# A change to a kernel

A Trainium2 kernel in raw Bass. Each change is traced through the code before it is run; then its result is given, and at the end why.

## The inputs

From the reference program:

~~~python
D_MODEL = 1024
BATCH = 1
SEQ = 256
DEPTH = 2
CTX_LEN = 256
GRID_W = 64
D_MIX = D_MODEL
DIFF_HEADS = 4
DIFF_HEAD_DIM = 32
DIFF_V_DIM = 2 * DIFF_HEAD_DIM
DIFF_WIDTH = DIFF_HEADS * DIFF_V_DIM
HGRN_HEADS = 4
HGRN_K = 128
HGRN_V = 128
HGRN_WIDTH = HGRN_HEADS * HGRN_V
HGRN_CHUNK = 32
SWA_Q_HEADS = 4
SWA_KV_HEADS = 2
SWA_GROUP = SWA_Q_HEADS // SWA_KV_HEADS
SWA_HEAD_DIM = 64
SWA_WIDTH = SWA_Q_HEADS * SWA_HEAD_DIM
WINDOW = 128
Q_BLOCK = 128
D_FF = 2816
N_EXPERTS = 8
TOP_K = 2
ROPE_BASE = 10000.0
NORM_EPS = 1e-6
IN_SIZES = (DIFF_WIDTH,) * 3 + (HGRN_WIDTH,) * 5 + (SWA_WIDTH, SWA_KV_HEADS * SWA_HEAD_DIM, SWA_KV_HEADS * SWA_HEAD_DIM)
D_IN = sum(IN_SIZES)
N_DENSE = (DEPTH + 1) // 2
N_MOE = DEPTH // 2
F32 = jnp.float32
kernel_name = 'hymba_style_diffusion_hybrid_trunk'
_drawn_inputs = setup_inputs
def setup_inputs(seed: int = 0) -> dict:
    key = jax.random.key(seed)
    ks = jax.random.split(key, 24)
    nrm = lambda k, shape, s: jax.random.normal(k, shape, F32) * s
    gain = lambda k, shape: 1.0 + 0.02 * jax.random.normal(k, shape, F32)
    return {
        'x': nrm(ks[0], (BATCH, SEQ, D_MODEL), 1.0),
        'c': nrm(ks[1], (BATCH, D_MODEL), 1.0),
        'ctx': nrm(ks[2], (BATCH, CTX_LEN, D_MODEL), 1.0),
        'c_ctx': nrm(ks[3], (D_MODEL,), 1.0),
        'ada_w': nrm(ks[4], (DEPTH, D_MODEL, 6 * D_MODEL), 0.5 * D_MODEL ** -0.5),
        'ada_b': nrm(ks[5], (DEPTH, 6 * D_MODEL), 0.02),
        'norm_mix_g': gain(ks[6], (DEPTH, D_MODEL)),
        'norm_ffn_g': gain(ks[7], (DEPTH, D_MODEL)),
        'w_in': nrm(ks[8], (DEPTH, D_MODEL, D_IN), D_MODEL ** -0.5),
        'w_out': nrm(ks[9], (DEPTH, D_MIX, D_MODEL), D_MIX ** -0.5),
        'diff_qk_norm_g': gain(ks[10], (DEPTH, 2, DIFF_HEAD_DIM)),
        'diff_lambda': nrm(ks[11], (DEPTH, 4, DIFF_HEAD_DIM), 0.1),
        'diff_subln_g': gain(ks[12], (DEPTH, DIFF_V_DIM)),
        'hgrn_lb_logits': nrm(ks[13], (2, DEPTH, HGRN_WIDTH), 0.5),
        'hgrn_norm_g': gain(ks[14], (DEPTH, HGRN_V)),
        'swa_qk_norm_g': gain(ks[15], (DEPTH, 2, SWA_HEAD_DIM)),
        'swa_sink': nrm(ks[16], (DEPTH, SWA_Q_HEADS), 0.5),
        'ffn_w1': nrm(ks[17], (N_DENSE, D_MODEL, D_FF), D_MODEL ** -0.5),
        'ffn_w3': nrm(ks[18], (N_DENSE, D_MODEL, D_FF), D_MODEL ** -0.5),
        'ffn_w2': nrm(ks[19], (N_DENSE, D_FF, D_MODEL), D_FF ** -0.5),
        'moe_router': nrm(ks[20], (N_MOE, D_MODEL, N_EXPERTS), D_MODEL ** -0.5),
        'moe_w1': nrm(ks[21], (N_MOE, N_EXPERTS, D_MODEL, D_FF), D_MODEL ** -0.5),
        'moe_w3': nrm(ks[22], (N_MOE, N_EXPERTS, D_MODEL, D_FF), D_MODEL ** -0.5),
        'moe_w2': nrm(ks[23], (N_MOE, N_EXPERTS, D_FF, D_MODEL), D_FF ** -0.5),
    }
def setup_inputs(seed=0):
    import zlib
    import numpy as np
    out = dict(_drawn_inputs(seed))
    spreads = {}
    factors = {'norm_mix_g': 6.389,
     'norm_ffn_g': 3.872,
     'diff_qk_norm_g': 8.0,
     'diff_lambda': 2.712,
     'diff_subln_g': 50.52,
     'hgrn_lb_logits': 8.0,
     'hgrn_norm_g': 6.904,
     'swa_qk_norm_g': 8.0,
     'swa_sink': 8.0}
    for name, (base, spread) in spreads.items():
        noise = np.random.default_rng([zlib.crc32(name.encode()), seed]).standard_normal(out[name].shape)
        drawn = base * np.exp(spread * noise) if base else spread * noise
        out[name] = jnp.asarray(drawn.astype(out[name].dtype))
    for name, factor in factors.items():
        out[name] = (out[name] * factor).astype(out[name].dtype)
    return out
~~~

## The kernel

This version passes the check below. Parts that the changes do not touch are left out, as marked.

~~~python
from contextlib import ExitStack
import math
import numpy as np
import concourse.bass as bass
import concourse.mybir as mybir
F32 = mybir.dt.float32
U8 = mybir.dt.uint8
BF16 = mybir.dt.bfloat16
I32 = mybir.dt.int32
ALU = mybir.AluOpType
ACT = mybir.ActivationFunctionType
AX = mybir.AxisListType
P = 128
D = 1024
KC = D // P
NT = 4
# ... lines 17 to 19 left out
D_FF = 2816
FC = D_FF // P
# ... lines 22 to 25 left out
NH = 4
C_AQK, C_AV, C_BQ, C_BI, C_BFF, C_BFB, C_BG, C_C = 0, 512, 768, 1280, 1792, 2304, 2816, 3328
LEVELS = [1, 2, 4, 8, 16, 32, 64]
FT = [(0, 512), (512, 512), (1024, 512), (1536, 512), (2048, 512), (2560, 256)]
# ... lines 30 to 32 left out
K_AT = {k: sum(K_WIDTH[j] for j in range(k)) for k in K_WIDTH}
# ... lines 34 to 82 left out
def trunk(nc, t):
    ctx = ExitStack()
    with ctx:
# ... lines 86 to 88 left out
        def S(name):
            if name not in sems:
                sems[name] = ctx.enter_context(nc.semaphore(name))
            return sems[name]
        X = sb("X", [P, NT, D])
# ... lines 94 to 114 left out
        STAT = sb("STAT", [P, 3, 96])
        PS = ctx.enter_context(nc.psum_tensor("PS", [P, 8, 512], F32))
        def B(i):
            return PS[:, i, :]
# ... lines 119 to 121 left out
        def A(at, *shape):
            n = int(np.prod(shape))
            a = int(at * 256)
            v = ARENA[:, a:a + n]
            names = "abcde"[:len(shape)]
            if len(shape) == 1:
                return v
            return v.rearrange(f"p ({' '.join(names)}) -> p {' '.join(names)}", **dict(zip(names[1:], shape[1:])))
# ... lines 130 to 144 left out
        XN = A(24, NT, D)
        HT = A(0, KC, 512)
        TMP = A(108, NT, 512)
        TMP2 = A(116, NT, 512)
        QKT = A(108, 4, 512)
        CT = A(116, 3, 512)
        AST = A(122, 6, 32, 2)
        EX = A(24, 4, 2, 512)
# ... lines 153 to 158 stand in the diff
        YT = A(24, 2, 512)
        ADAB = [A(124, 512), A(101, 512)]
        MROW = [A(126, 512), A(103, 512)]
        def parts(at, kib, *shape):
            v = ARENA[:, 256 * at:256 * (at + kib)].bitcast(BF16).rearrange(
                "p (h a b) -> p h a b", h=2, b=shape[-1])
            return v[:, 0], v[:, 1]
        ACTH, ACTL = parts(16, 44, FC, 512)
        HTH, HTL = parts(113, 16, KC, 512)
        MTH, MTL = parts(0, 16, KC, 512)
        WSPLIT = [parts(61 + 16 * i, 16, KC, 512) for i in range(2)]
        HSPLIT = [parts(145 + 8 * i, 8, KC // 2, 512) for i in range(2)]
        UT = A(93, 4, 512)
        FTMP = A(61, 8, 512)
        in_layer0 = {
# ... lines 174 to 178 left out
            "o_added": 2 * NT, "out_mm": 2 * NT}
# ... lines 180 to 183 left out
        for step in ("s", "mx", "nb", "exp", "r", "ratio", "p", "pt", "at", "pv", "o"):
            in_layer0["a_" + step] = 2 * NH * NT
        def since(L, name):
            return L * in_layer0[name]
# ... lines 188 to 195 left out
        def rows_of(v):
            return v.rearrange("p k n -> p (k n)").rearrange("p (c n) -> p c n", n=D)
        def item(key, place, pieces, used, split=False, part=lambda v: v):
            loads[place] += 16 * len(pieces)
            it = dict(place=place, full=loads[place], raw=part(RAW_AT[place]),
                      place_free=sorted({free[b] for b in BLOCKS[place] if b in free}),
                      loads=[(ada_view(RAW_AT[place]) if where == "ada" else
# ... lines 203 to 207 left out
            if split:
                kind = "H" if place[0] == "H" else "W"
                users = slot_users[kind]
                hi, lo = (HSPLIT if kind == "H" else WSPLIT)[len(users) % 2]
                it["number"] = len(slot_users["H"]) + len(slot_users["W"]) + 1
                it["hi"], it["lo"] = part(hi), part(lo)
# ... lines 214 to 228 left out
                    ("bi", "N", C_BI, 512, "act"), ("bg", "N", C_BG, 512, "act")):
                for u in (lat if key == "bg" else range(4)):
                    out.append((key, u, kind, c0, w, eng))
            return out
        def ada_view(v):
            return v.rearrange("p k n -> p (k n)").rearrange("p (k n) -> p k n", n=2048)
        def ada_item(L, j, place):
# ... lines 236 to 250 stand in the diff
                    ada_item(0, j, ("R0", "R1", "E0", "E1")[j])
            units = proj_units(L)
            for g, key in enumerate(dict.fromkeys(u[0] for u in units)):
                c0, w = next((u[3], u[4]) for u in units if u[0] == key)
                last = max(i for i, u in enumerate(units) if u[0] == key)
                if key == "c":
                    pieces = [(slice(64 * n, 64 * n + 64), cols(t["w_in"][L], C_C + 64 * h, 64))
                              for n, h in enumerate((0, 2, 1, 3))]
                    pieces.append((slice(256, 512), cols(t["w_in"][L], C_C + 256, 256)))
                else:
                    pieces = [(slice(0, w), cols(t["w_in"][L], c0, w))]
                item((key, L), f"R{g % 2}", pieces, ("proj_mm", since(L, "proj_mm") + last + 1))
                if L == 0:
                    for j in {1: (4, 5, 6, 7), 2: (8, 9), 3: (10, 11)}.get(g, ()):
                        ada_item(0, j, ("E2", "E1")[j % 2])
            n_out = NT if L == 0 else 2
            for h in range(2):
                for half in range(2):
                    item(("out", L, h, half), f"H{half}",
                         [(slice(0, 512), cols(t["w_out"][L], 512 * h, 512)[:, 4 * half:4 * half + 4, :])],
                         ("out_half", 2 * L + h + 1) if half == 0 else ("out_mm", since(L, "out_mm") + n_out * (h + 1)),
                         split=True)
            if L == 0:
                for key in FFN_LOADS:
                    n = key[-1]
                    place = {"w1": "R0", "w3": "R0", "ada": "R1", "w2": f"R{n % 2}"}[key[0]]
                    if key[0] == "ada":
                        ada_item(1, n, place)
                    elif key[0] == "w2":
                        rows = min(4 * P, D_FF - 4 * P * n)
                        src = t["ffn_w2"][0][4 * P * n:4 * P * n + rows, :].rearrange("(c p) n -> p c n", p=P)
                        item(key, place, [(None, src)], ("ffn_y_mm", n + 1), split=True,
                             part=lambda v, r=rows // P: v[:, 0:2 * r, :])
                    else:
                        f0, w = FT[n]
                        item(key, place, [(slice(0, w), cols(t["ffn_" + key[0]][0], f0, w))],
                             ("ffn_u_mm" if key[0] == "w1" else "ffn_v_mm", 4 * n + w // P),
# ... lines 288 to 292 left out
        def act_split(act, key):
# ... lines 294 to 296 left out
            act.activation(it["hi"], raw, ACT.Copy).then_inc(S("split_hi"), 1)
        def dve_split(dve, key):
            it = items[key]
            dve.wait_ge(S("split_hi"), it["number"])
            dve.tensor_tensor(it["lo"], it["raw"], it["hi"], ALU.subtract).then_inc(S("split_lo"), 1)
        def pe_parts(pe, key):
            it = items[key]
            pe.wait_ge(S("split_lo"), it["number"])
            return it["hi"], it["lo"]
        def gate(L, which, r):
            return GATE[:, which, r, :] if L == 0 else GATE[:, 0, 1 - which, :]
        ENG = ("pe", "act", "dve", "pool")
        stage_count = {e: 0 for e in ENG}
        def stage_end(eng, me):
            eng.drain().then_inc(S(f"{me}_stage_done"), 1)
            stage_count[me] += 1
            for other in ENG:
                if other != me:
                    eng.wait_ge(S(f"{other}_stage_done"), stage_count[me])
# ... lines 316 to 321 left out
        def ada_steps(L, i):
            turned = [("turned", 0, 0)]
            if i == 0:
                return turned
            return turned + [("gate", 2 * (i - 1) + half, r) for half in range(2) for r in rng(L)]
# ... lines 327 to 329 left out
        for L in range(DEPTH):
# ... lines 331 to 335 left out
        def pe_ada_mm(pe, L, j):
            i, kk = divmod(j, 4)
            w = ada_view(raw_full(pe, ("ada", L, j)))
            ps = B(ADA_ACC)
            if kk == 0:
                if 3 * L + i >= 1:
                    pe.wait_ge(S("ada_row"), 3 * L + i)
                if (L, i) in ((0, 2), (1, 0)):
                    pe.wait_ge(S("ada_cp"), ada_first[L, i])
            for n in range(2):
                for g in range(4):
                    mm = pe.matmul(ps[32 * g:32 * g + 32, :], SC[:, 2 * kk + n, :], w[:, n, 512 * g:512 * g + 512],
                                   start=kk == 0 and n == 0, stop=False)
            if kk == 3:
                if i == 0:
                    pe.wait_ge(S("adab_loaded"), 16 * (L + 1))
                for g in range(4):
                    at = K_AT[K_E12] + 2 * (4 * i + g)
                    mm = pe.matmul(ps[32 * g:32 * g + 2, :], K[0:12, at:at + 2], ADAB[L][0:12, :], start=False, stop=True)
            mm.then_inc(S("ada_mm"), 1)
        def act_ada_row(act, L, i):
            act.wait_ge(S("ada_mm"), 12 * L + 4 * i + 4)
            if 3 * L + i >= 1:
                act.wait_ge(S("ada_spread"), ada_first[L, i])
            act.activation(MROW[L], B(ADA_ACC), ACT.Copy).then_inc(S("ada_row"), 1)
        def pe_ada_spread(pe, L, i, step):
            kind, g, r = ada_steps(L, i)[step]
            n, b = ada_first[L, i] + step, ada_bank(L, i)
            if step == 0:
                pe.wait_ge(S("ada_row"), 3 * L + i + 1)
            if n >= 1:
                pe.wait_ge(S("ada_cp"), n)
            if kind == "turned":
                for c in range(4):
                    mm = pe.matmul(B(b)[:, 8 * c:8 * c + 8], MROW[L][:, P * c:P * c + P], kc(K_SEL8), start=True, stop=True)
            else:
                rows = slice(32 * g, 32 * g + 2)
                sel = K[rows, K_AT[K_SELT] + P * r:K_AT[K_SELT] + P * r + P]
                mm = pe.matmul(B(b), sel, MROW[L][rows, :], start=True, stop=True)
            mm.then_inc(S("ada_spread"), 1)
        def dve_ada_cp(dve, L, i, step):
            kind, g, r = ada_steps(L, i)[step]
            b = ada_bank(L, i)
            dve.wait_ge(S("ada_spread"), ada_first[L, i] + step + 1)
            if kind == "gate":
                half = g % 2
                dve.tensor_copy(gate(L, i - 1, r)[:, 512 * half:512 * half + 512], B(b)).then_inc(S("ada_cp"), 1)
                return
            src = B(b)[:, 0:32].rearrange("p (c m h r) -> p m h c r", c=4, m=2, h=2)
            for m in {0: (0, 1), 1: (3,), 2: (4,)}[i]:
                ins = dve.tensor_copy(MT[:, L, m, :, :].rearrange("p (h c) r -> p h c r", h=2), src[:, m % 2])
            ins.then_inc(S("ada_cp"), 1)
        def dve_ada_gain(dve, L, m):
            g = {1: GMIX, 4: GFFN}[m]
            dve.wait_ge(S("ada_cp"), ada_first[L, 0 if m == 1 else 2] + 1)
            dve.scalar_tensor_tensor(out=MT[:, L, m, :, :], in0=MT[:, L, m, :, :], scalar=1.0, in1=bc(g[:, L, :], 2, 2),
# ... lines 392 to 407 stand in the diff
            if v == 1:
                act_split(act, SPLIT_ITEMS[0])
            for k in range(1, KC, 2):
                act.wait_ge(S(n + "tp"), KC * v + k + 1)
                for r in sorted({x // 2 for x in tt}):
# ... lines 413 to 420 stand in the diff
                pool.wait_ge(S("filled"), 2)
            pool.tensor_scalar(STAT[:, 1, a:b], STAT[:, 0, a:b], 1.0 / D, EPS, ALU.mult, ALU.add).then_inc(S(n + "ms"), 1)
            pool.wait_ge(S(n + "ms"), v + 1)
            pool.tensor_tensor(STAT[:, 2, a:b], STAT[:, 1, a:b], NEGH[:, 0:b - a], ALU.pow).then_inc(S(n + "rstd"), 1)
        def dve_norm(dve, L, which):
            n, tt, v = "norm_", norm_tiles(L, which), 2 * L + which
# ... lines 427 to 429 left out
            for x in tt:
                dve.tensor_scalar(XN[:, x, :], X[:, x, :], STAT[:, 2, x:x + 1], None, ALU.mult).then_inc(S(n + "xn"), 1)
            if v == 0:
                dve_ada_cp(dve, 0, 0, 0)
                dve_ada_gain(dve, 0, 1)
                dve.wait_ge(S("ada_gained"), 1)
            if v == 1:
                dve_split(dve, SPLIT_ITEMS[0])
            for k in range(0, KC, 2):
                dve.wait_ge(S(n + "tp"), KC * v + k + 1)
                for r in sorted({x // 2 for x in tt}):
                    dve.tensor_scalar(HT[:, k, 256 * r:256 * r + 256], B(k % 4)[:, 256 * r:256 * r + 256],
                                      MT[:, L, 3 * which + 1, k, r:r + 1], MT[:, L, 3 * which, k, r:r + 1],
                                      ALU.mult, ALU.add).then_inc(S(n + "ht_dve"), 1)
        def pe_norm(pe, L, which):
            n, tt, v = "norm_", norm_tiles(L, which), 2 * L + which
            nr = len({x // 2 for x in tt})
            pe.wait_ge(S(n + "xn"), 4 * v + len(tt))
            for k in range(KC):
                if v == 0 and k == 4:
                    pe_ada_spread(pe, 0, 0, 0)
                if k >= 4:
                    pe.wait_ge(S(n + ("ht_act" if k % 2 else "ht_dve")), 8 * v + nr * ((k - 4) // 2 + 1))
                for x in tt:
# ... lines 454 to 457 left out
        def proj_places(L):
            seen = {"act": 0, "dve": 0}
            for n, (key, u, kind, c0, w, eng) in enumerate(proj_units(L)):
# ... lines 461 to 467 left out
        for i, at in ((1, (6, 6, 6, 7, 7)), (2, (16, 16, 17, 17, 18))):
            for step in range(5):
                ADA_IN_PROJ.setdefault(at[step], []).append(("spread", i, step))
        def proj_part(L, key, u, w):
            late = L == DEPTH - 1 and (key == "bq" or key in ("aqk", "c") and u in CTX_TILES)
            return slice(256, 512) if late else slice(0, 512 if key in ("bff", "bfb", "bq") else w)
# ... lines 474 to 507 left out
        def act_proj_one(act, L, n):
            key, u, kind, w, eng, bank, i = list(proj_places(L))[n]
            act.wait_ge(S("proj_mm"), since(L, "proj_mm") + n + 1)
            if key == "bq":
                part = proj_part(L, key, u, w)
                act.activation(Q[:, u, part], B(bank)[:, part], ACT.Silu).then_inc(S("proj_act"), 1)
            elif key in ("bi", "bg"):
                act.activation((V if key == "bi" else G)[:, u, :], B(bank), ACT.Copy).then_inc(S("proj_act"), 1)
# ... lines 516 to 549 left out
        def dve_qk(dve, L):
# ... lines 551 to 557 left out
            dve.tensor_reduce(STAT[:, 0, 0:64], TMP.rearrange("p a (g d) -> p (a g) d", d=32), AX.X, ALU.add).then_inc(S(n + "ss"), 1)
            dve.tensor_reduce(STAT[:, 0, 64:88].rearrange("p (a g) -> p a g", g=6),
                              TMP2[:, :, 0:384].rearrange("p a (g d) -> p a g d", d=64), AX.X, ALU.add).then_inc(S(n + "ss"), 1)
            dve.wait_ge(S(n + "rstd"), since(L, n + "rstd") + 2)
            dve.tensor_tensor(a3, a3, bc(STAT[:, 2, 0:64], 2, 32), ALU.mult).then_inc(S(n + "x"), 1)
            for x in range(NT):
                v = CQKV[:, x, 0:384].rearrange("p (g d) -> p g d", d=64)
                dve.tensor_tensor(v, v, bc(STAT[:, 2, 64 + 6 * x:70 + 6 * x], 2, 64), ALU.mult).then_inc(S(n + "x"), 1)
# ... lines 566 to 574 left out
        def pool_qk(pool, L):
            n = "qk_"
            pool.wait_ge(S(n + "ss"), since(L, n + "ss") + 2)
            pool.tensor_scalar(STAT[:, 1, 0:64], STAT[:, 0, 0:64], 1.0 / 32, EPS, ALU.mult, ALU.add).then_inc(S(n + "ms"), 1)
            pool.tensor_scalar(STAT[:, 1, 64:88], STAT[:, 0, 64:88], 1.0 / 64, EPS, ALU.mult, ALU.add).then_inc(S(n + "ms"), 1)
            pool.wait_ge(S(n + "ms"), since(L, n + "ms") + 2)
            pool.tensor_tensor(STAT[:, 2, 0:64], STAT[:, 1, 0:64], NEGH[:, :], ALU.pow).then_inc(S(n + "rstd"), 1)
            pool.tensor_tensor(STAT[:, 2, 64:88], STAT[:, 1, 64:88], NEGH[:, 0:24], ALU.pow).then_inc(S(n + "rstd"), 1)
            pool.wait_ge(S(n + "gained"), since(L, n + "gained") + 4)
            for x in LAT_TILES:
                for src, dim, g, kcos, ksin in ((AQK[:, x, :], 32, 16, K_C32, K_S32),
# ... lines 586 to 601 left out
                    pool.tensor_tensor(src, TMP[:, x, 0:w], TMP2[:, x, 0:w], ALU.add).then_inc(S(n + "rotated"), 1)
# ... lines 603 to 693 left out
        def pool_levels(pool, L):
# ... lines 695 to 746 left out
        def act_states(act, L):
            n = "s_"
            rows, nt = out_rows(L)
            act.activation(G[:, rows, :], G[:, rows, :], ACT.Silu).then_inc(S(n + "g"), 1)
            for i in range(3):
                for d in range(2):
# ... lines 753 to 755 left out
                    act.activation(KDT[:, d, :, :], B(4 * (i % 2) + d).rearrange("p (h k) -> p h k", k=P),
                                   ACT.Copy).then_inc(S(n + "kd"), 1)
            for j in range(nt):
                act.wait_ge(S(n + "o"), since(L, n + "o") + j + 1)
                for h in range(NH):
                    act.activation(SQJ[:, j, P * h:P * h + P], B(j)[:, P * h:P * h + P], ACT.Square,
                                   accum_out=STAT[:, 0, 48 + NH * j + h:49 + NH * j + h]).then_inc(S(n + "sq"), 1)
        def dve_states(dve, L):
# ... lines 764 to 766 left out
            for i in range(3):
                for d in range(2):
# ... lines 769 to 772 left out
                    for h in range(NH):
# ... lines 774 to 776 left out
                        else:
                            total = TB[d][:, NT * h + x:NT * h + x + 1]
                            dve.scalar_tensor_tensor(out=SST[:, i, d, h, :], in0=SST[:, i - 1, d, h, :], scalar=total,
                                                     in1=ps, op0=ALU.mult, op1=ALU.add).then_inc(S(n + "st"), 1)
# ... lines 781 to 787 left out
        def pool_states(pool, L):
            nt = out_rows(L)[1]
            for n, dim, a, ready in (("dp_", 64, 0, L + 1), ("s_", 128, 48, since(L, "s_sq") + NH * nt)):
                pool.wait_ge(S("dp_ss" if n == "dp_" else "s_sq"), ready)
                b = a + NH * nt
                pool.tensor_scalar(STAT[:, 1, a:b], STAT[:, 0, a:b], 1.0 / dim, EPS, ALU.mult, ALU.add).then_inc(S(n + "ms"), 1)
                pool.wait_ge(S(n + "ms"), L + 1)
                pool.tensor_tensor(STAT[:, 2, a:b], STAT[:, 1, a:b], NEGH[:, 0:b - a], ALU.pow).then_inc(S(n + "rstd"), 1)
# ... lines 796 to 798 left out
        def dve_post(dve, L, step):
# ... lines 800 to 804 left out
            elif step == 1:
                dve.wait_ge(S(n + "sq"), L + 1)
                dve.tensor_reduce(STAT[:, 0, 0:NH * nt].rearrange("p (a g) -> p a g", g=NH),
                                  sq.rearrange("p a (g d) -> p a g d", d=64), AX.X, ALU.add).then_inc(S(n + "ss"), 1)
# ... lines 809 to 812 left out
            elif step == 4:
                dve.wait_ge(S(n + "rstd"), L + 1)
                for j, x in enumerate(tiles(L)):
                    mv = MIXAC[:, x, 0:256].rearrange("p (g d) -> p g d", d=64)
                    dve.tensor_tensor(mv, mv, bc(STAT[:, 2, NH * j:NH * j + NH], 2, 64), ALU.mult).then_inc(S(n + "x"), 1)
# ... lines 818 to 837 left out
        def act_qkt(act, L):
            for b in range(0, 7, 2):
                act.wait_ge(S("t_tp"), since(L, "t_tp") + b + 1)
                act.activation(QKT[:, b, :] if b < 4 else CT[:, b - 4, :], B(b), ACT.Copy).then_inc(S("t_act"), 1)
# ... lines 842 to 848 left out
        def pe_att(pe, L):
# ... lines 850 to 854 left out
            for s in range(len(us) + 3):
# ... lines 856 to 877 left out
                if 2 <= s < len(us) + 2:
                    u = s - 2
                    pe.wait_ge(S(n + "p"), since(L, n + "p") + u + 1)
                    if u >= 1:
                        pe.wait_ge(S(n + "at"), since(L, n + "at") + u)
# ... lines 883 to 885 left out
                if s >= 3:
                    u = s - 3
                    kind, h, x = us[u]
                    pe.wait_ge(S(n + "at"), since(L, n + "at") + u + 1)
# ... lines 890 to 896 left out
        def act_att(act, L):
            n, us = "a_", units(L)
            act_proj_one(act, L, FIRST)
            for s in range(len(us) + 3):
                if s < len(us):
# ... lines 902 to 906 left out
                    if kind == "D":
                        for m in range(2):
                            ins = act.activation(EX[:, s % 4, m, 0:nk], B(2 * (s % 2) + m)[:, 0:nk], ACT.Exp,
                                                 bias=AST[:, 1, s, m:m + 1], scale=32 ** -0.5,
                                                 accum_out=AST[:, 2, s, m:m + 1])
# ... lines 912 to 919 left out
                if 2 <= s < len(us) + 2:
# ... lines 921 to 925 left out
                    act.activation(AT[:, u % 2, 0:nk], B(4)[:, 0:nk], ACT.Copy).then_inc(S(n + "at"), 1)
            act_proj_one(act, L, len(proj_units(L)) - 1)
        def dve_att(dve, L):
            n, us = "a_", units(L)
            for s in range(len(us) + 4):
# ... lines 931 to 937 left out
                if s < len(us):
# ... lines 939 to 947 left out
                    else:
                        dve.tensor_reduce(AST[:, 0, s, 0:1], B(2 * (s % 2))[:, 0:nk], AX.X, ALU.max).then_inc(S(n + "mx"), 1)
# ... lines 950 to 952 left out
                if 1 <= s <= len(us):
# ... lines 954 to 957 left out
                    if kind == "D":
# ... lines 959 to 964 left out
                        dve.scalar_tensor_tensor(out=e, in0=EX[:, u % 4, 1, 0:nk], scalar=AST[:, 5, u, 0:1], in1=e,
                                                 op0=ALU.mult, op1=ALU.add).then_inc(S(n + "p"), 1)
                    else:
                        dve.tensor_tensor(AST[:, 5, u, 0:1], AST[:, 2, u, 0:1], AST[:, 3, u, 0:1], ALU.add).then_inc(S(n + "ratio"), 1)
# ... lines 969 to 977 left out
        def pe_out(pe, L):
# ... lines 979 to 986 left out
            for h in range(2):
                for half in range(2):
                    hi, lo = pe_parts(pe, ("out", L, h, half))
                    for i, x in enumerate(ts):
                        for j in range(KC // 2):
                            k = 4 * half + j
                            for m, (a, b) in enumerate(((MTH, hi), (MTH, lo), (MTL, hi))):
# ... lines 994 to 999 left out
        def act_out(act, L):
            n, a = "o_", P * tiles(L)[0]
            for half in range(2):
                act_split(act, ("out", L, 0, half))
            for k in range(KC):
                act.wait_ge(S(n + "tp"), KC * L + k + 1)
# ... lines 1006 to 1011 stand in the diff
            for half in range(2):
                dve_split(dve, ("out", L, 0, half))
            for k in range(KC):
                dve.wait_ge(S(n + "mt_hi"), KC * L + k + 1)
                dve.tensor_tensor(MTL[:, k, a:], B(k % 4)[:, a:], MTH[:, k, a:],
                                  ALU.subtract).then_inc(S(n + "mt_lo"), 1)
            for half in range(2):
                dve_split(dve, ("out", L, 1, half))
            for h in range(2):
                for j, x in enumerate(ts):
                    i = len(ts) * h + j
                    dve.wait_ge(S("out_mm"), since(L, "out_mm") + i + 1)
                    if i >= 2:
                        dve.wait_ge(S(n + "added"), since(L, n + "added") + i - 1)
                    c = slice(512 * h, 512 * h + 512)
# ... lines 1027 to 1060 stand in the diff
                        for w in (hi, lo):
                            if c == 0 and w is lo:
                                pe.wait_ge(S("split_lo"), number)
                            for k in range(KC):
                                if i == 0 and key[0] == "w1" and w is hi:
                                    pe.wait_ge(S("in_lo"), k + 1)
                                for x in (HTH, HTL) if w is hi else (HTH,):
                                    mm = pe.matmul(B(b0 + i % 3), w[:, k, P * c:P * c + P], x[:, k, :],
# ... lines 1069 to 1135 stand in the diff
        RAW = [A(12 * s, 3 * D) for s in range(NSLOT)]
        WHI = [v.bitcast(BF16).rearrange("p (n two) -> p n two", two=2)[:, :, 1] for v in RAW]
        WLO = [A(96 + 6 * s, 3 * D // 2).bitcast(BF16) for s in range(NSLOT)]
        UA = A(144, 2, HB * SLOTS)
        AEH = UA.bitcast(BF16).rearrange("p a (n two) -> p a n two", two=2)[:, :, :, 1]
        AEL = A(152.5, HB * SLOTS).bitcast(BF16).rearrange("p (a n) -> p a n", a=2)
        HE = A(157, KC * SLOTS).bitcast(BF16).rearrange("p (k h s) -> p k h s", k=KC, h=2)
# ... lines 1143 to 1150 left out
        Y = X[:, 0:2, :]
# ... lines 1152 to 1177 left out
        def dve_route(dve):
# ... lines 1179 to 1186 left out
            for r in range(2):
                then(dve.tensor_reduce(RV[:, r, :], lg, AX.X, ALU.max))
                then(dve.tensor_tensor(RT[:, 1, :, :], lg, bc(RV[:, r, :], 2, 8), ALU.is_equal))
                then(dve.tensor_tensor(RT[:, 2, :, :], RT[:, 1, :, :], rev, ALU.mult))
                then(dve.tensor_reduce(RV[:, 2 + r, :], RT[:, 2, :, :], AX.X, ALU.max))
# ... lines 1192 to 1196 left out
            dve.tensor_tensor(RT[:, 8, :, :], RT[:, 3, :, :], RT[:, 4, :, :], ALU.add).then_inc(S("r_sel"), 1)
# ... lines 1198 to 1223 left out
        def act_route(act):
# ... lines 1225 to 1227 left out
            for j in range(4):
                act.activation(XLH[:, j // 2, 512 * (j % 2):512 * (j % 2) + 512], B(4 + j),
                               ACT.Copy).then_inc(S("r_high"), 1)
# ... lines 1231 to 1288 left out
        def pe_moe(pe):
            def uv_piece(i, q, bank0):
                pe.wait_ge(S("m_lo"), NPIECE * i + q + 1)
                hi, lo = WHI[q % NSLOT], WLO[q % NSLOT]
# ... lines 1293 to 1305 left out
            def y_piece(i, q):
                pe.wait_ge(S("m_lo"), NPIECE * i + q + 1)
                hi, lo = WHI[q % NSLOT], WLO[q % NSLOT]
                c0, c1 = YBLOCKS[q - 16]
                for c in range(c0, c1):
# ... lines 1311 to 1314 left out
                    for h in range(2):
                        at = D * (c - c0) + 512 * h
# ... lines 1317 to 1351 left out
        def act_tokens(act, i):
            for h in range(2):
                act.wait_ge(S("m_gathered"), 2 * i + h + 1)
                act.activation(HEH[:, 4 * h:4 * h + 4, :], B(GBANK + h)[:, 0:4 * SLOTS].rearrange("p (k s) -> p k s", s=SLOTS),
                               ACT.Copy).then_inc(S("m_he_hi"), 1)
        def dve_tokens(dve, i):
            for h in range(2):
                dve.wait_ge(S("m_he_hi"), 2 * i + h + 1)
                dve.tensor_tensor(HEL[:, 4 * h:4 * h + 4, :], B(GBANK + h)[:, 0:4 * SLOTS].rearrange("p (k s) -> p k s", s=SLOTS),
                                  HEH[:, 4 * h:4 * h + 4, :], ALU.subtract).then_inc(S("m_he_lo"), 1)
# ... lines 1362 to 1365 left out
        def act_output(act):
            for h in range(2):
                act.activation(YE[0:SLOTS, 512 * h:512 * h + 512], B(YBANK + h)[0:SLOTS, :], ACT.Copy).then_inc(S("m_ye"), 1)
        def act_silu_u(act, i, half):
            for n, (b0, b1) in enumerate(GROUPS):
                act.wait_ge(S("m_full"), FULL * i + 6 * half + n + 1)
                act.activation(UA[:, half, SLOTS * b0:SLOTS * b1], B(UBANK + n)[:, 0:SLOTS * (b1 - b0)],
                               ACT.Silu).then_inc(S("m_u"), 1)
        def dve_add(dve, x, count):
            for h in range(2):
                dve.wait_ge(S("m_scattered"), count + h + 1)
                v = Y[:, x, 512 * h:512 * h + 512]
                dve.tensor_tensor(v, B(YBANK + h), v, ALU.add).then_inc(S("m_added"), 1)
        def dve_hidden(dve, i, half):
# ... lines 1380 to 1385 left out
            dve.tensor_tensor(AEL[:, half, :], UA[:, half, :], AEH[:, half, :], ALU.subtract).then_inc(S("m_ae_lo"), 1)
# ... lines 1387 to 1398 left out
        def dve_moe(dve):
            def body(i, e):
                for q in range(NPIECE):
                    n = piece_words(q)
                    dve.wait_ge(S(f"m_raw{q % NSLOT}"), 16 * (3 * i + q // NSLOT + 1))
                    dve.tensor_tensor(WLO[q % NSLOT][:, 0:n], RAW[q % NSLOT][:, 0:n], WHI[q % NSLOT][:, 0:n],
                                      ALU.subtract).then_inc(S("m_lo"), 1)
# ... lines 1406 to 1429 left out
        def dve_moe_last(dve):
            for j in range(4):
                v = Y[:, j // 2, 512 * (j % 2):512 * (j % 2) + 512]
                dve.tensor_tensor(v, B(4 + j), v, ALU.add).then_inc(S("y_added"), 1)
            dve.wait_ge(S("y_added"), 4)
        def dve_last(dve):
            dve.tensor_tensor(Y, Y, gate(1, 1, 1).unsqueeze(1).to_broadcast([P, 2, D]), ALU.mult).then_inc(S("y_gated"), 1)
            dve.wait_ge(S("y_gated"), 1)
            dve.tensor_tensor(X[:, 2:4, :], X[:, 2:4, :], Y, ALU.add).then_inc(S("x_done"), 1)
# ... lines 1439 to 1455 left out
        def dve_setup(dve):
# ... lines 1457 to 1472 left out
            dve.tensor_tensor(LBT[:, 2, :, :], l1, LBT[:, 0, :, :], ALU.subtract).then_inc(S("lb_ready"), 1)
# ... lines 1474 to 1496 left out
        def act_silu_c(act):
            act.wait_ge(S("filled"), 1)
            act.wait_ge(S("vecs_copied"), 1)
            act.activation(SC[:, :, 0:2], B(ROWS_BANK)[:, 0:16].rearrange("p (r k) -> p k r", r=2),
                           ACT.Silu).then_inc(S("sc_ready"), 1)
# ... lines 1502 to 1509 left out
        def _(sp):
# ... lines 1511 to 1513 left out
            sp.dma_start(X[:, 0:2, :], t["ctx"][0].rearrange("(a p) n -> p a n", p=P)).then_inc(S("ctx_loaded"), 16)
            sp.dma_start(X[:, 2:4, :], t["x"][0].rearrange("(a p) n -> p a n", p=P)).then_inc(S("x_loaded"), 16)
# ... lines 1516 to 1529 left out
            sp.dma_start(t["out"][0].rearrange("(a p) n -> p a n", p=P), X[:, 2:4, :]).then_inc(S("stored"), 16)
            sp.wait_ge(S("stored"), 16)
        @block.tensor
        def _(pe):
# ... lines 1534 to 1536 left out
            for j in range(4):
                pe_ada_mm(pe, 0, j)
            for L in range(DEPTH):
                for stage in (lambda e, l: pe_norm(e, l, 0), pe_mix, pe_levels, pe_states, pe_out):
                    stage(pe, L)
                    stage_end(pe, "pe")
# ... lines 1543 to 1549 left out
                stage_end(pe, "pe")
            pe_moe_first(pe)
            stage_end(pe, "pe")
            pe_moe(pe)
            stage_end(pe, "pe")
            pe_moe_last(pe)
            stage_end(pe, "pe")
        @block.scalar
        def _(act):
            act_load(act)
            act_silu_c(act)
            for L in range(DEPTH):
                for stage in (lambda e, l: act_norm(e, l, 0), act_mix, None, act_states, act_out):
                    if stage:
                        stage(act, L)
                    stage_end(act, "act")
# ... lines 1566 to 1569 left out
                    act_route(act)
                stage_end(act, "act")
            act_tokens(act, 0)
            stage_end(act, "act")
            act_moe(act)
            stage_end(act, "act")
            stage_end(act, "act")
# ... lines 1577 to 1587 stand in the diff
        @block.vector
        def _(dve):
            dve_fill(dve)
            for L in range(DEPTH):
                dve_norm(dve, L, 0)
                stage_end(dve, "dve")
                dve_mix(dve, L)
                stage_end(dve, "dve")
                dve_levels(dve, L)
                stage_end(dve, "dve")
                dve_states(dve, L)
                stage_end(dve, "dve")
                dve_out(dve, L)
                stage_end(dve, "dve")
# ... lines 1602 to 1606 left out
                stage_end(dve, "dve")
# ... lines 1608 to 1610 left out
            stage_end(dve, "dve")
            dve_moe(dve)
            stage_end(dve, "dve")
            stage_end(dve, "dve")
# ... lines 1615 to 1619 left out
def kernel(**inputs):
# ... lines 1621 to 1629 left out
    t["out"] = nc.dram_tensor("out_x", (1, 256, D), F32, kind="ExternalOutput").ap()
# ... lines 1631 to 1633 left out
~~~

## The check

Each version is built for the chip and then run in the instruction-level simulator with its race detector on. The run must end, and the outputs must be finite and agree with the reference within bounds. A version can fail by a data race, a semaphore race, a deadlock, NaN or inf, wrong values, a read of memory that it has not written, or a refusal by the build. The simulator fills memory that was never written with NaN and refuses most reads of bytes that still belong to an earlier tile.

## Change 1, to the kernel above

~~~diff
--- before.py
+++ after.py
@@ -153,6 +153,7 @@
         AT = A(124, 2, 512)
         SQ = A(124, NT, 256)
         SQJ = A(40, NT, 512)
+        SQX = [A(0, NT, D), A(93, NT, D)]
         LAMV = A(68, DEPTH, 4, 32)
         ROWS = A(57, P)
         MASKF = A(60, len(LEVELS) * P)
@@ -236,15 +237,11 @@
             i, kk = divmod(j, 4)
             src = t["ada_w"][L].rearrange("(k p) n -> p k n", p=P)[:, 2 * kk:2 * kk + 2, 2048 * i:2048 * i + 2048]
             item(("ada", L, j), place, [("ada", src)], ("ada_mm", 12 * L + j + 1))
-        FFN_ITEMS = []
-        for n in range(len(FT)):
-            FFN_ITEMS += [("w1", n), ("ada", 1, 2 * n), ("w3", n), ("ada", 1, 2 * n + 1)]
-        FFN_ITEMS += [("w2", n) for n in range(6)]
-        SPLIT_ITEMS = [key for key in FFN_ITEMS if key[0] != "ada"]
-        FFN_LOADS = [SPLIT_ITEMS[0], ("ada", 1, 0), SPLIT_ITEMS[1]]
-        for j in range(1, 12):
-            FFN_LOADS += [SPLIT_ITEMS[j + 1], ("ada", 1, j)]
-        FFN_LOADS += SPLIT_ITEMS[13:]
+        SPLIT_ITEMS = [(w, n) for n in range(len(FT)) for w in ("w1", "w3")] + [("w2", n) for n in range(6)]
+        ADA_CHUNKS = {40 * (j + 1) // 12: j for j in range(12)}
+        FFN_LOADS = [(4 * (m - 2) + 1, 0, key) for m, key in enumerate(SPLIT_ITEMS)]
+        FFN_LOADS += [(0 if j == 0 else 40 * j // 12, 1, ("ada", 1, j)) for j in range(12)]
+        FFN_LOADS = [key for _, _, key in sorted(FFN_LOADS, key=lambda load: load[:2])]
         for L in range(DEPTH):
             if L == 0:
                 for j in range(4):
@@ -392,16 +389,24 @@
                                      op0=ALU.add, op1=ALU.mult).then_inc(S("ada_gained"), 1)
         def norm_tiles(L, which):
             return list(range(NT)) if which == 0 else list(tiles(L))
+        def act_squares(act, v):
+            L, which = divmod(v, 2)
+            tt = norm_tiles(L, which)
+            for j, x in enumerate(tt):
+                if v == 0 and x % 2 == 0:
+                    act.wait_ge(S("ctx_loaded" if x == 0 else "x_loaded"), 16)
+                if v == 2:
+                    act.wait_ge(S("ffn_added"), 2 * x + 2)
+                if which == 1:
+                    act.wait_ge(S("o_added"), since(L, "o_added") + len(tt) + j + 1)
+                act.activation(SQX[v > 0][:, x, :], X[:, x, :], ACT.Square,
+                               accum_out=STAT[:, 0, x:x + 1]).then_inc(S("norm_ss"), 1)
         def act_norm(act, L, which):
             n, tt, v = "norm_", norm_tiles(L, which), 2 * L + which
             if v == 0:
                 act_setup(act)
-            for x in tt:
-                if v == 0 and x % 2 == 0:
-                    act.wait_ge(S("ctx_loaded" if x == 0 else "x_loaded"), 16)
-                act.activation(A(0, D), X[:, x, :], ACT.Square,
-                               accum_out=STAT[:, 0, x:x + 1]).then_inc(S(n + "ss"), 1)
-                act.wait_ge(S(n + "ss"), 4 * v + tt.index(x) + 1)
+            if v == 0:
+                act_squares(act, 0)
             if v == 0:
                 act_ada_row(act, 0, 0)
                 act.wait_ge(S("ada_gained"), 1)
@@ -413,8 +418,9 @@
                     act.activation(HT[:, k, 256 * r:256 * r + 256], B(k % 4)[:, 256 * r:256 * r + 256], ACT.Identity,
                                    bias=MT[:, L, 3 * which, k, r:r + 1],
                                    scale=MT[:, L, 3 * which + 1, k, r:r + 1]).then_inc(S(n + "ht_act"), 1)
-        def pool_norm(pool, L, which):
-            n, tt, v = "norm_", norm_tiles(L, which), 2 * L + which
+        def pool_norm(pool, v):
+            n, (L, which) = "norm_", divmod(v, 2)
+            tt = norm_tiles(L, which)
             a, b = tt[0], tt[-1] + 1
             pool.wait_ge(S(n + "ss"), 4 * v + len(tt))
             if v == 0:
@@ -1006,6 +1012,7 @@
                 act.activation(MTH[:, k, a:], B(k % 4)[:, a:], ACT.Copy).then_inc(S(n + "mt_hi"), 1)
             for half in range(2):
                 act_split(act, ("out", L, 1, half))
+            act_squares(act, 2 * L + 1)
         def dve_out(dve, L):
             n, ts = "o_", list(tiles(L))
             a = P * ts[0]
@@ -1027,34 +1034,53 @@
                     dve.tensor_tensor(YT[:, i % 2, :], B(i), gate(L, 0, x // 2)[:, c], ALU.mult).then_inc(S(n + "gated"), 1)
                     dve.wait_ge(S(n + "gated"), since(L, n + "gated") + i + 1)
                     dve.tensor_tensor(X[:, x, c], X[:, x, c], YT[:, i % 2, :], ALU.add).then_inc(S(n + "added"), 1)
+        def ffn_chunks(key):
+            m = SPLIT_ITEMS.index(key)
+            return range(4 * m, 4 * m + FT[key[1]][1] // P)
         def pe_ffn(pe):
             pending = []
-            for key in FFN_ITEMS:
-                if key[0] == "ada":
-                    pe_ada_mm(pe, 1, key[2])
-                    if key[2] % 4 == 3:
-                        pending = [(key[2] // 4, step) for step in range(len(ada_steps(1, key[2] // 4)))]
-                elif key[0] == "w2":
+            for key in SPLIT_ITEMS:
+                if key[0] == "w2":
                     if key[1] == 0:
                         for i, step in pending:
                             pe_ada_spread(pe, 1, i, step)
                         pe.wait_ge(S("ada_cp"), ada_end(1, 2))
                     hi, lo = (v.rearrange("p k n -> p (k n)") for v in pe_parts(pe, key))
-                    for c in range(4 * key[1], min(4 * key[1] + 4, FC)):
-                        if c == 0 or c >= 20:
-                            pe.wait_ge(S("ffn_lo"), FC - 2 if c == 0 else c + 1)
+                    cs = range(4 * key[1], min(4 * key[1] + 4, FC))
+                    last = key[1] == 5
+                    def y_block(c, x):
+                        for n, (a, w) in enumerate(((ACTH, hi), (ACTH, lo), (ACTL, hi))):
+                            for h in range(2):
+                                at = D * (c - 4 * key[1]) + 512 * h
+                                mm = pe.matmul(B(2 * x + h), a[:, c, P * x:P * x + P], w[:, at:at + 512],
+                                               start=c == 0 and n == 0, stop=c == FC - 1 and n == 2)
+                        return mm
+                    if last:
+                        pe.wait_ge(S("ffn_lo"), FC)
                         for x in range(NT):
-                            for n, (a, w) in enumerate(((ACTH, hi), (ACTH, lo), (ACTL, hi))):
-                                for h in range(2):
-                                    at = D * (c - 4 * key[1]) + 512 * h
-                                    mm = pe.matmul(B(2 * x + h), a[:, c, P * x:P * x + P], w[:, at:at + 512],
-                                                   start=c == 0 and n == 0, stop=c == FC - 1 and n == 2)
+                            for c in cs:
+                                mm = y_block(c, x)
+                            mm.then_inc(S("ffn_y"), 1)
+                        continue
+                    for c in cs:
+                        if c == 0:
+                            pe.wait_ge(S("ffn_lo"), FC - 2)
+                            pe.wait_ge(S("ffn_act"), FC)
+                        for x in range(NT):
+                            mm = y_block(c, x)
                     mm.then_inc(S("ffn_y_mm"), 1)
                 else:
                     b0, sem, ev = (0, "ffn_u_mm", "ffn_u") if key[0] == "w1" else (3, "ffn_v_mm", "ffn_act")
                     hi, lo, number = items[key]["hi"], items[key]["lo"], items[key]["number"]
                     pe.wait_ge(S("split_hi"), number)
-                    for c in range(FT[key[1]][1] // P):
+                    for c, chunk in enumerate(ffn_chunks(key)):
+                        if chunk in ADA_CHUNKS:
+                            j = ADA_CHUNKS[chunk]
+                            pe_ada_mm(pe, 1, j)
+                            if j % 4 == 3:
+                                pending = [(j // 4, step) for step in range(len(ada_steps(1, j // 4)))]
+                        elif pending:
+                            pe_ada_spread(pe, 1, *pending.pop(0))
                         i = 4 * key[1] + c
                         if i >= 3:
                             pe.wait_ge(S(ev), i - 2)
@@ -1069,67 +1095,73 @@
                                                    start=k == 0 and w is hi and x is HTH,
                                                    stop=k == KC - 1 and w is lo)
                         mm.then_inc(S(sem), 1)
-                        if pending:
-                            i_ada, step = pending.pop(0)
-                            pe_ada_spread(pe, 1, i_ada, step)
         def act_ffn(act):
             for k in range(KC):
                 act.wait_ge(S("norm_ht_act" if k % 2 else "norm_ht_dve"), 8 + 2 * (k // 2 + 1))
                 act.activation(HTH[:, k, :], HT[:, k, :], ACT.Copy).then_inc(S("in_hi"), 1)
-            for key in FFN_ITEMS:
-                if key in SPLIT_ITEMS[:-1]:
+            for key in SPLIT_ITEMS:
+                if key != SPLIT_ITEMS[-1]:
                     act_split(act, SPLIT_ITEMS[SPLIT_ITEMS.index(key) + 1])
-                if key[0] == "ada":
-                    if key[2] % 4 == 3:
-                        act_ada_row(act, 1, key[2] // 4)
-                elif key[0] != "w2":
-                    for i in range(4 * key[1], min(4 * key[1] + 4, FC)):
-                        if key[0] == "w1":
-                            act.wait_ge(S("ffn_u_mm"), i + 1)
-                            if i >= 4:
-                                act.wait_ge(S("ffn_lo"), i - 3)
-                            act.activation(UT[:, i % 4, :], B(i % 3), ACT.Silu).then_inc(S("ffn_u"), 1)
-                        else:
-                            act.wait_ge(S("ffn_act"), i + 1)
-                            act.activation(ACTH[:, i, :], UT[:, i % 4, :], ACT.Copy).then_inc(S("ffn_hi"), 1)
+                if key[0] == "w2":
+                    continue
+                for c, chunk in enumerate(ffn_chunks(key)):
+                    if ADA_CHUNKS.get(chunk, 0) % 4 == 3:
+                        act_ada_row(act, 1, ADA_CHUNKS[chunk] // 4)
+                    i = 4 * key[1] + c
+                    if key[0] == "w1":
+                        act.wait_ge(S("ffn_u_mm"), i + 1)
+                        if i >= 4:
+                            act.wait_ge(S("ffn_lo"), i - 3)
+                        act.activation(UT[:, i % 4, :], B(i % 3), ACT.Silu).then_inc(S("ffn_u"), 1)
+                    else:
+                        act.wait_ge(S("ffn_act"), i + 1)
+                        act.activation(ACTH[:, i, :], UT[:, i % 4, :], ACT.Copy).then_inc(S("ffn_hi"), 1)
+            act_squares(act, 2)
         def dve_ffn(dve):
             for k in range(KC):
                 dve.wait_ge(S("in_hi"), k + 1)
                 dve.tensor_tensor(HTL[:, k, :], HT[:, k, :], HTH[:, k, :], ALU.subtract).then_inc(S("in_lo"), 1)
-            pending = None
-            for key in FFN_ITEMS:
-                if key in SPLIT_ITEMS[:-1]:
+            pending = []
+            for key in SPLIT_ITEMS:
+                if key == ("w2", 0):
+                    for i, step in pending:
+                        dve_ada_cp(dve, 1, i, step)
+                    dve_ada_gain(dve, 1, 4)
+                if key != SPLIT_ITEMS[-1]:
                     dve_split(dve, SPLIT_ITEMS[SPLIT_ITEMS.index(key) + 1])
-                if key[0] == "ada":
-                    if key[2] % 4 == 3:
-                        pending = key[2] // 4
-                else:
-                    if pending is not None:
-                        for step in range(len(ada_steps(1, pending))):
-                            dve_ada_cp(dve, 1, pending, step)
-                        if pending != 1:
-                            dve_ada_gain(dve, 1, 1 if pending == 0 else 4)
-                        pending = None
+                if key[0] == "w2":
+                    continue
+                chunks = ffn_chunks(key)
+                for c, chunk in enumerate(chunks):
+                    if ADA_CHUNKS.get(chunk, 0) % 4 == 3:
+                        j = ADA_CHUNKS[chunk]
+                        pending = [(j // 4, step) for step in range(len(ada_steps(1, j // 4)))]
+                    elif pending and chunk not in ADA_CHUNKS:
+                        i_ada, step = pending.pop(0)
+                        dve_ada_cp(dve, 1, i_ada, step)
+                        if i_ada == 0:
+                            dve_ada_gain(dve, 1, 1)
                     if key[0] == "w3":
-                        chunks = range(4 * key[1], min(4 * key[1] + 4, FC))
-                        for i in chunks:
-                            dve.wait_ge(S("ffn_u"), i + 1)
-                            dve.wait_ge(S("ffn_v_mm"), i + 1)
-                            dve.tensor_tensor(UT[:, i % 4, :], B(3 + i % 3), UT[:, i % 4, :],
-                                              ALU.mult).then_inc(S("ffn_act"), 1)
-                        for i in chunks:
-                            dve.wait_ge(S("ffn_hi"), i + 1)
-                            dve.tensor_tensor(ACTL[:, i, :], UT[:, i % 4, :], ACTH[:, i, :],
-                                              ALU.subtract).then_inc(S("ffn_lo"), 1)
-            dve.wait_ge(S("ffn_y_mm"), 6)
-            for i in range(8):
-                x, h = i // 2, i % 2
-                dve.tensor_tensor(FTMP[:, i, :], B(i), gate(0, 1, x // 2)[:, 512 * h:512 * h + 512],
-                                  ALU.mult).then_inc(S("ffn_gated"), 1)
-            for i in range(8):
-                x, c = i // 2, slice(512 * (i % 2), 512 * (i % 2) + 512)
-                dve.wait_ge(S("ffn_gated"), i + 1)
-                dve.tensor_tensor(X[:, x, c], X[:, x, c], FTMP[:, i, :], ALU.add)
+                        i = 4 * key[1] + c
+                        dve.wait_ge(S("ffn_u"), i + 1)
+                        dve.wait_ge(S("ffn_v_mm"), i + 1)
+                        dve.tensor_tensor(UT[:, i % 4, :], B(3 + i % 3), UT[:, i % 4, :],
+                                          ALU.mult).then_inc(S("ffn_act"), 1)
+                if key[0] == "w3":
+                    for c in range(len(chunks)):
+                        i = 4 * key[1] + c
+                        dve.wait_ge(S("ffn_hi"), i + 1)
+                        dve.tensor_tensor(ACTL[:, i, :], UT[:, i % 4, :], ACTH[:, i, :],
+                                          ALU.subtract).then_inc(S("ffn_lo"), 1)
+            for x in range(NT):
+                dve.wait_ge(S("ffn_y"), x + 1)
+                for h in range(2):
+                    dve.tensor_tensor(FTMP[:, 2 * x + h, :], B(2 * x + h), gate(0, 1, x // 2)[:, 512 * h:512 * h + 512],
+                                      ALU.mult).then_inc(S("ffn_gated"), 1)
+                for h in range(2):
+                    c = slice(512 * h, 512 * h + 512)
+                    dve.wait_ge(S("ffn_gated"), 2 * x + h + 1)
+                    dve.tensor_tensor(X[:, x, c], X[:, x, c], FTMP[:, 2 * x + h, :], ALU.add).then_inc(S("ffn_added"), 1)
         SLOTS = 96
         NPIECE, NSLOT = 24, 8
         HALF, HB = D_FF // 2, FC // 2
@@ -1577,11 +1609,16 @@
         @block.gpsimd
         def _(pool):
             for L in range(DEPTH):
-                for stage in (lambda e, l: pool_norm(e, l, 0), pool_qk, pool_levels, pool_states, None):
-                    if stage:
-                        stage(pool, L)
+                if L == 0:
+                    pool_norm(pool, 0)
+                stage_end(pool, "pool")
+                for stage in (pool_qk, pool_levels, pool_states):
+                    stage(pool, L)
                     stage_end(pool, "pool")
-                pool_norm(pool, L, 1)
+                pool_norm(pool, 2 * L + 1)
+                stage_end(pool, "pool")
+                if L == 0:
+                    pool_norm(pool, 2)
                 stage_end(pool, "pool")
             for _ in range(3):
                 stage_end(pool, "pool")
~~~

### Trace

1. Hunks in order.
- `SQX` adds two junk areas, arena 0..16 KiB and 93..109 KiB.
- `SPLIT_ITEMS`, `ADA_CHUNKS` and `FFN_LOADS` reorder the loads into R0 and R1.
- `act_squares` replaces the squares loop. It writes STAT row 0 and increments `norm_ss`.
- `pool_norm` now takes v.
- `act_out` ends with `act_squares(act, 2 * L + 1)`.
- `pe_ffn` interleaves ada work by chunk, splits the last w2 item by token tile, adds `ffn_y`, and waits on `ffn_act`.
- `act_ffn` and `dve_ffn` follow the same chunks. `ffn_added` is new.
- The gpsimd block moves pool_norm one stage earlier for v=1, 2, 3.

2. Chunk numbering. `ADA_CHUNKS` maps 3,6,10,13,16,20,23,26,30,33,36,40 to j=0..11, all distinct. `ffn_chunks` gives m=0..9 the chunks 0..39, m=10 gives 40,41 and m=11 gives 44,45. Every ada key is met once, and chunks 42 and 43 are not keys. The three engines test the same dictionary. `.get(chunk, 0) % 4 == 3` is false by default and true at 13, 26 and 40 only, which matches the `j % 4 == 3` test on PE.

3. Load order. Split loads have keys 4(m-2)+1: -7,-3,1,5,...,37,41,...,61. Ada loads have 0,3,6,10,13,16,20,23,26,30,33,36. The sorted list begins w1 0, w3 0, ada 0, w1 1, ada 1, w3 1. Can a blocked load hold up one that its own release needs? Ada j follows the use of ada j-1 in R1, at chunk 40j//12, which equals its key. From m=2 to m=12, split load m into R0 follows the split of m-1, at the start of item m-2, chunk 4(m-2). Each load is needed later, at 40(j+1)//12 or at 4(m-1). Middle case: m=8 has key 25, behind ada 7 with key 23. Ada 7 is released at chunk 23 and m=8 is first needed at chunk 28. At the end, w2 0 (key 41) is needed at 44, and w2 1 goes to R1 after ada 11, consumed at 40. No cycle results. The relative order of split items stays SPLIT_ITEMS order, so `number` still matches the order of the splits.

4. Ada handshakes. j=3 at chunk 13: PE runs `pe_ada_mm` before that chunk's product, and ACT reaches `act_ada_row` after `ffn_act` 5, which DVE gave at chunk 12. Chunk 14: PE spreads after `ada_row` 4, DVE copies, then runs the gain. j=7 at 26: ACT copies the row. Chunks 27, 28 and 29 take the steps, if `rng(1)` has one element as `gate(1, ...)` ignoring r suggests. DVE waits at 27 inside w1 3, but PE at 27 needs `ada_row` 5 and `ffn_u` 13, from ACT, and `ada_cp` 12, which DVE gave at chunk 14. ACT at i=12..15 needs `ffn_lo` up to 12, which DVE finished in w3 2. j=8 at 30 waits `ada_row` 5, available since 26. j=11 at 40: steps fall on 41, 44 and 45. With more steps, PE issues the rest at w2 0 and DVE copies them before `dve_split` at w2 0. Both sides progress.

5. Banks in w2. All eight banks become accumulators. Are 0..5 free at c=0? The wait `ffn_lo` 20 does not cover chunks 20 and 21, but `pe.wait_ge(S("ffn_act"), FC)` does: DVE has read the V banks, and each of its products waited for `ffn_u`. The ada banks are covered by `ada_cp` at `ada_end(1, 2)`. The last item waits `ffn_lo` 22 before reading ACTH/ACTL chunks 20 and 21. Items w2 0 to w2 4 use c=0..19 only.

6. Removed count: `ffn_y_mm` now stops at 5, while the item w2 5 still records `ffn_y_mm` 6 as its use. Would anything wait for 6? The W slots alternate. w2 5 is item 17, and later split items are `("out", 1, ...)` in H places, which use the other list. No later W user appears. The raw-place bookkeeping lines are left out, but `raw` and the split halves are separate areas, and the slot release for w2 5 itself asks w2 3, count 4. DVE's old wait for 6 is gone with the diff. The missing increment has no printed consumer.

7. FTMP occupies 61..77 KiB, exactly WSPLIT[0]. DVE writes it after `ffn_y` 1 while PE still runs x=1..3. Item 17 is odd, hence WSPLIT[1] at 77..93. The last reader of WSPLIT[0] is w2 4, earlier on PE; the Trainium skill's TensorE page states that matmuls complete in program order, so `ffn_y` 1 covers it. For x=0, DVE reads banks 0 and 1 while PE writes 2 and 3, and likewise through x=3. No bank is shared.

8. Square counts. v=0, 1, 2 give 4 each and v=3 gives 2. The Pool waits are 4, 8, 12 and 14. `o_added` for L=0 waits 5..8 and for L=1 waits 8+2+1=11 and 12. DVE increments per i=len(ts)*h+j, so these counts mean that the h=1 half of tile x is added, and the h=0 half came before. `ffn_added` 2x+2 is both halves of tile x. `accum_out` on ACT is an SBUF column, as before.

9. STAT lifetime. Are columns 0..3 written at out while the states stage still needs them? `pool_states` and the `dp_` norm lie in the earlier stage, and the whole printed `dve_out` does not touch STAT. v=1's row 2 is read by `dve_norm` at the start of the ffn stage. Pool overwrites it only after `norm_ss` 12, which follows `ffn_added`, later on DVE. The v=2 result is read in the next stage.

10. Stage counts. Pool: 1 + 3 + 1 + 1 = 6 per layer plus 3, as before.

11. The self-wait on `norm_ss` is gone, but each tile writes its own 4 KiB of `SQX`. v=0 writes 0..16. HT is written there later, by DVE after rstd and by ACT itself after `ada_gained`. Whether a setup load uses 4..16 is in left-out lines.

12. 93..109 is the sensitive area. It covers UT 93..101, `ADAB[1]` 101..103 and `MROW[1]` 103..105. For v=2, the UT readers precede `ffn_added` on DVE, and PE's uses of MROW and ADAB precede `ffn_y`. For v=1, in the out stage, tile 2 writes 101..105. UT and MROW are written only in the next stage. `ADAB[1]` is filled by a DMA whose issue point is left out. If that load precedes the end of out, the squares spoil or race with it; if it waits for the ffn stage, `stage_end` orders them. Other residents of 93..109 during out are likewise unprinted. For v=3, tiles 2 and 3 write 101..109, and the WLO area is written only in later stages.

13. Weighing. The schedule, counts, banks and slot reuse close on printed lines. The riskiest access is the v=1 square into 101..103. The printed `pe.wait_ge(S("adab_loaded"), 16 * (L + 1))` orders only PE's read after the DMA, so the issue point remains open. No printed line shows a failure. The forecast is a pass, with a race or wrong values through `ADAB[1]` as the main alternative.

Verdict before the run: it passes the check (chance of passing: 69 in 100).

### Result

The version passed the check. It also gave the right result on a Trainium2 chip.

## Why change 1 passed

A near version failed with a data race:

~~~text
PsumBankConflict: PSUM bank conflict (core 0): DVE READ(PS) and the earlier PE WRITE(PS) both use PSUM bank 3, partitions 0-31, and nothing orders them: the earlier instruction is PE instruction #2485 and engine DVE is only synchronized with PE instructions through #2473.
Prior Instruction I-3298 :  PE Matmult out=[dt.float32@PS_set+1536:[[4096, 128], [1, 512]]] in=[dt.bfloat16@ARENA_set+31744:[[82432, 128], [1, 512]], dt.bfloat16@ARENA_set+19584:[[82432, 128], [1, 128]]] start_tensor_calc=False stop_tensor_calc=False tile_size=(128, 128) tile_position=(0, 0) 
[cut]
~~~

From that version to this one:

~~~diff
--- before.py
+++ after.py
@@ -1066,4 +1066,5 @@
                         if c == 0:
                             pe.wait_ge(S("ffn_lo"), FC - 2)
+                            pe.wait_ge(S("ffn_act"), FC)
                         for x in range(NT):
                             mm = y_block(c, x)
@@ -1116,4 +1117,5 @@
                         act.wait_ge(S("ffn_act"), i + 1)
                         act.activation(ACTH[:, i, :], UT[:, i % 4, :], ACT.Copy).then_inc(S("ffn_hi"), 1)
+            act_squares(act, 2)
         def dve_ffn(dve):
             for k in range(KC):
~~~

The easiest place to break is the start of the w2 products, where `B(2 * x + h)` reuses the three V banks, `B(3 + i % 3)`. `pe.wait_ge(S("ffn_lo"), FC - 2)` asks only for 20, so DVE may still owe the products of chunks 20 and 21, in banks 5 and 3. The added `pe.wait_ge(S("ffn_act"), FC)` holds PE until both reads are done. Each of them follows `ffn_u`, so the U banks are free too.

The near version lacks that wait, and its message names a DVE read and a PE write of bank 3. The other added line, `act_squares(act, 2)`, comes last in `act_ffn` and touches no PSUM bank, so it has no part in this conflict. The PE operands decode to c = 0, x = 1, h = 1 with ACTL and hi: offset 31744 is 62 KiB, and 19584 is 38.25 KiB. That is the twelfth w2 matmul, and #2485 is twelve after #2473. The DVE read is therefore likely chunk 21, ordered only by `ffn_v_mm` 22.

The kernel before the change had only the 20 wait. There DVE made the last ada copies after all its w3 work, so `pe.wait_ge(S("ada_cp"), ada_end(1, 2))` covered the banks. Now the last copy likely falls at chunk 45, before that chunk's product.

The rule comes from the message. The PSUM page agrees: two engines in one bank and quadrant collide on the chip.

The trace in hindsight. The forecast was right. Step 5 decided it: it saw that 20 leaves chunks 20 and 21 open and named the `ffn_act` wait that closes them. Step 5 did not say why the older kernel managed without the wait, namely that moving the DVE copies into the chunks weakened the `ada_cp` wait. Step 13 ranked the v = 1 square into 101..103 KiB as riskiest instead.

Steps 11 and 12 rested on left-out lines: setup loads in 4..16 KiB, the issue point of the `ADAB[1]` load, and other residents of 93..109 KiB. Step 4 rested on the unprinted `rng`. The simulator pass settles that no race or wrong value arose there in the checked run. The separate chip run gave the right result.

To carry over. When work is interleaved earlier on one engine, check every wait on that work's semaphore that also covered, by queue order, other reads, here the PSUM bank reads behind `ada_cp`.
